# Modulated transformer-style block: branch mixers, projection, and Strassen-Winograd gated feed-forward

A Trainium2 kernel in Tile, and a series of changes to it. Each change is traced through the code, then its result is given.

The kernel normalises and modulates 1024 sequence tokens and 8 single-step tokens, runs convolution, gating, pooling and projection branches, then a gated feed-forward built from seven block products. The large fp32 products are each three TensorE matmuls on high and low parts (`mm3`) accumulating in a PSUM bank, which VectorE or ScalarE empties. Large SBUF tiles live in the pool `big`, one buffer per tag; `slot` takes a tag name from `free` and `drop` gives it back. Python generators in `sides` are advanced by `step()` and so interleave normalisation, operand preparation and stores with the main loops. The framework orders engines by the tiles they read and write, and a tile waits for a slot of its tag at its first write.

## The inputs

The reference program's inputs, by name, type and shape:

~~~text
x_prompt: float32 [1, 1024, 1024]
x_sample: float32 [8, 1, 1024]
c_prompt: float32 [1, 1024]
c_sample: float32 [8, 1024]
state_conv_a: float32 [1, 8, 30, 256]
state_pool_b: float32 [1, 8, 15, 256]
state_conv_d: float32 [1, 8, 2, 256]
w_ada: float32 [1, 1024, 6144]
b_ada: float32 [1, 6144]
g_pre_mix: float32 [1, 1024]
g_post_mix: float32 [1, 1024]
w_in: float32 [1, 1024, 2048]
conv_a_w: float32 [1, 31, 256]
conv_a_b: float32 [1, 256]
ln_a_g: float32 [1, 256]
ln_a_b: float32 [1, 256]
pool_w: float32 [1, 4, 64, 64]
pool_scale: float32 [1, 256]
ln_c_g: float32 [1, 256]
ln_c_b: float32 [1, 256]
sgu_w: float32 [1, 4, 128, 128]
sgu_b: float32 [1, 4, 128]
conv_d_w: float32 [1, 3, 256]
w_out: float32 [1, 1024, 1024]
g_pre_ffn: float32 [1, 1024]
g_post_ffn: float32 [1, 1024]
w_gate: float32 [1, 1024, 2816]
w_up: float32 [1, 1024, 2816]
w_down: float32 [1, 2816, 1024]
~~~

## The kernel

This version passes the check below. Parts that the changes do not touch are left out, as marked.

~~~python
import numpy as np
import concourse.bacc as bacc
import concourse.bass as bass
import concourse.tile as tile
from concourse import mybir
from concourse.bass_utils import run_bass_kernel_spmd
F32 = mybir.dt.float32
F32R = mybir.dt.float32r
I32 = mybir.dt.int32
AF = mybir.ActivationFunctionType
ALU = mybir.AluOpType
P = 128
D = 1024
KD = 8
SEQ = 1024
ND = 8
T = SEQ + ND
GW = 256
DFF = 2816
W = 344
NC = 3
NT = DFF // P
KH = NT // 2
CW = (256, 256, 260, 260)
CO = (0, 256, 512, 772)
CP = (256, 256, 260, 252)
CM = 260
G0 = 512
ORDER_GU = ("P1", "P6", "P5", "P7", "P2", "P3", "P4")
ORDER_DN = ("P1", "P6", "P7", "P4", "P5", "P3", "P2")
NP = 3
RMS_EPS = 1e-6
LN_EPS = 1e-5
VB, VGPRE, VGPOST, VGFFN, VGPF = 0, 48, 56, 64, 72
VCAW, VCAB, VLAG, VLAB, VPS, VCDW, VINVW, VEPS, VW00, VB0 = 80, 142, 144, 146, 148, 150, 156, 158, 159, 161
NV = 163
IN_ORDER = [2, 0, 3, 1]
def build(nc, tc, a, o, dr):
    from contextlib import ExitStack
    ctx = ExitStack()
    with ctx:
        const = ctx.enter_context(tc.tile_pool(name="const", bufs=1))
        big = ctx.enter_context(tc.tile_pool(name="big", bufs=1))
        sm = ctx.enter_context(tc.tile_pool(name="sm", bufs=2))
        pp = ctx.enter_context(tc.tile_pool(name="pp", bufs=8, space=bass.MemoryType.PSUM))
        def psum():
            return pp.tile([P, 512], F32, tag="ps", name="ps")
        tagof, keep, rings = {}, [], {}
        def bt(shape, dt, tag, name):
            t = big.tile(shape, dt, tag=tag, name=name)
            tagof[id(t)] = tag
            keep.append(t)
            return t
        def ring(nm, n=3):
            i = rings.get(nm, 0)
            rings[nm] = (i + 1) % n
            return f"{nm}{i}"
        free = []
        wrs = ["wr0", "wr1", "wr2"]
        def slot(shape, name, dt=F32):
            return bt(shape, dt, free.pop(0), name)
        def drop(*tiles):
            for t in tiles:
                free.append(tagof.pop(id(t)))
        def load(shape, src, name, tag=None):
            t = const.tile(shape, F32, name=name, tag=tag or name)
            nc.sync.dma_start(out=t, in_=src)
            return t
        sides = []
        def step():
            for g in list(sides):
                if next(g, "end") == "end":
                    sides.remove(g)
        def drain(g):
            if g in sides:
                sides.remove(g)
            for _ in g:
                pass
        def put(dst, src, n=2):
            def g():
                for _ in range(n):
                    yield
                nc.sync.dma_start(out=dst, in_=src)
            sides.append(g())
        cs = sm.tile([P, KD, 32], F32, tag="tmp", name="cs", bufs=4)
        nc.sync.dma_start(out=cs, in_=a["c"])
        xk = [big.tile([P, T], F32, tag=f"y{k}", name=f"x{k}") for k in range(KD)]
        def x_load(part):
            for k in range(KD):
                if part == 0:
                    nc.sync.dma_start(out=xk[k][:, 0:2 * W], in_=a["xa"][k])
                else:
                    nc.sync.dma_start(out=xk[k][:, 2 * W:T], in_=a["xb"][k])
# ... lines 94 to 96 left out
        ones = const.tile([P, P], F32, name="ones")
        nc.vector.memset(ones, 1.0)
        def v(i, n=1):
            return vec[:, i:i + n]
        def fetch(src, kt, n):
            raw = bt([P, kt, n], F32, wrs.pop(0), "wr")
            nc.sync.dma_start(out=raw, in_=src)
            return raw
# ... lines 105 to 115 left out
        def add_weights(src, kt=KD, n=P, tags=None, lo_eng=None):
            stream.append((src, kt, n, tags, lo_eng))
        def w_fetch():
            if stream:
                e = stream.pop(0)
                inflight.append((fetch(*e[:3]), e))
# ... lines 122 to 130 left out
        def w_next():
            if inflight or stream:
                w_split()
            w_fetch()
        def w_take():
            if not ready:
                w_next()
            return ready.pop(0)
        def mm3(out, w, x, start, stop, more=False):
            (wh, wl), (xh, xl) = w, x
            nc.tensor.matmul(out, wh, xh, start=start, stop=False, skip_group_check=more)
            nc.tensor.matmul(out, wh, xl, start=False, stop=False, skip_group_check=more)
            nc.tensor.matmul(out, wl, xh, start=False, stop=stop, skip_group_check=more)
        def cols(c):
            return slice(W * c, W * c + W)
        def npc(c):
            return W if c < 2 else W - ND
        DS = slice(W - ND, W)
        sig = sm.tile([P, KD, 32], F32, tag="tmp", name="csig", bufs=4)
        nc.scalar.activation(out=sig, in_=cs, func=AF.Sigmoid)
        csil = const.tile([P, KD, 32], F32, tag="q3", name="csil")
        nc.vector.tensor_tensor(out=csil, in0=cs, in1=sig, op=ALU.mult)
        mod = const.tile([P, 12, 4, 9], F32, name="mod")
        gmul = {}
        for nm in ("g1", "gt1", "g2", "gt2"):
            gmul[nm] = const.tile([P, KD, 9], F32, name=nm)
        def ada_fetch(s, q, start=False):
            if start:
                t = big.tile([P, 2, 4, P], F32, tag=("y8", "y9", "y11", "y13")[q] if s % 2 else f"t{q}", name="adas")
            else:
                t = bt([P, 2, 4, P], F32, wrs.pop(0), "wr")
            nc.sync.dma_start(out=t, in_=a["wada"][s, q])
            return t
        def ada_mm(acc, q, piece):
            for kk in range(2):
                k = 2 * q + kk
                for g in range(4):
                    nc.tensor.matmul(acc[32 * g:32 * g + 32, :P], csil[:, k, :], piece[:, kk, g, :], start=(k == 0), stop=(k == KD - 1))
        def ada_evac(acc, eng):
            st = sm.tile([P, P], F32, tag="ada", name="ada", bufs=1)
            (eng.copy if eng is nc.scalar else eng.tensor_copy)(out=st, in_=acc[:, :P])
            return st
        def ada_turn(st):
            tp = psum()
            nc.tensor.transpose(tp[:, :P], st, ident)
            return tp
        def ada_finish(s, st, tp=None):
            tp = tp or ada_turn(st)
            tv = tp[:, :P].rearrange("p (g r) -> p g r", g=4)[:, :, 0:9]
            nc.vector.tensor_tensor(out=mod[:, s], in0=tv, in1=v(VB + 4 * s, 4)[:, :, None].to_broadcast([P, 4, 9]), op=ALU.add)
            if s < 4:
                t0 = 2 * s
                nc.vector.scalar_tensor_tensor(out=gmul["g1"][:, t0:t0 + 2], in0=mod[:, s, 2:4], scalar=1.0,
                                               in1=v(VGPRE + t0, 2)[:, :, None].to_broadcast([P, 2, 9]), op0=ALU.add, op1=ALU.mult)
            else:
                t = s - 4
                nc.gpsimd.tensor_scalar(out=gmul["gt1"][:, t], in0=mod[:, s, 0], scalar1=v(VGPOST + t), scalar2=None, op0=ALU.mult)
                nc.gpsimd.tensor_scalar(out=gmul["g2"][:, t], in0=mod[:, s, 2], scalar1=1.0, scalar2=v(VGFFN + t),
                                        op0=ALU.add, op1=ALU.mult)
                nc.gpsimd.tensor_scalar(out=gmul["gt2"][:, t], in0=mod[:, s, 3], scalar1=v(VGPF + t), scalar2=None, op0=ALU.mult)
# ... lines 191 to 207 left out
        def sh1(k):
            return mod[:, k // 2, k % 2]
        def sh2(k):
            return mod[:, 4 + k, 1]
        def newton(vv, y, t, p, out):
# ... lines 213 to 221 left out
        def newton_step(vv, y, t, out):
            nc.vector.tensor_tensor(out=t, in0=y, in1=y, op=ALU.mult)
            nc.vector.scalar_tensor_tensor(out=t, in0=vv, scalar=-0.5, in1=t, op0=ALU.mult, op1=ALU.mult)
            nc.vector.scalar_tensor_tensor(out=out, in0=t, scalar=1.5, in1=y, op0=ALU.add, op1=ALU.mult)
        def small_rsqrt(src, n, out, scale, eps):
            m = src.shape[0]
            vv = sm.tile([P, 9], F32, tag="nv", name="nv")[:m, :n]
            y = sm.tile([P, 9], F32, tag="ny", name="ny")[:m, :n]
            t = sm.tile([P, 9], F32, tag="nt", name="nt")[:m, :n]
            p = sm.tile([P, 9], F32, tag="np", name="np")[:m, :n]
            nc.vector.tensor_scalar(out=vv, in0=src, scalar1=scale, scalar2=eps, op0=ALU.mult, op1=ALU.add)
            newton(vv, y, t, p, out)
        def wide_r(S, tag, W=W, root=True):
            ps = psum()
            nc.tensor.matmul(ps[:, :W], ones, S, start=True, stop=True)
            y = sm.tile([P, W], F32, tag="nw1", name="nw1", bufs=1)
            t = sm.tile([P, W], F32, tag="nw2", name="nw2", bufs=1)
            r = vv = const.tile([P, W], F32, tag=tag, name="r")
# ... lines 240 to 244 left out
            else:
                p = sm.tile([P, W], F32, tag="tmp", name="nw3", bufs=4)[:, :W]
# ... lines 247 to 249 left out
        def compact_r(S, n, out):
            nb = -(-n // P)
            offs = [min(P * b, n - P) for b in range(nb)]
            m9 = sm.tile([P, 9], F32, tag="ns", name="ns")
# ... lines 254 to 260 left out
            r9 = sm.tile([P, 9], F32, tag="nr", name="nr")
            small_rsqrt(m9[:, :nb], nb, r9[:, :nb], 1.0 / D, RMS_EPS)
            yield
            for b0 in range(0, nb, 4):
                ps = psum()
                w0 = 0
                for b in range(b0, min(b0 + 4, nb)):
                    dg = sm.tile([P, P], F32, tag="dg", name="dg")
# ... lines 269 to 275 left out
        def w0_fetch(q):
            w0[q] = fetch(a["w_first"][q], 2, 4 * P)
        def w0_split(q, lo_eng=None):
            hi = lo = None
            if q == 3:
                hi = big.tile([P, 2, 4 * P], F32R, tag="y14", name="w0h")
                lo = big.tile([P, 2, 4 * P], F32R, tag="y15", name="w0l")
            w0[q] = split(w0[q], 2, 4 * P, hi, lo, lo_eng=lo_eng)
        def first_w(j):
            return lambda k: tuple(t[:, k % 2, P * j:P * j + P] for t in w0[k // 2])
        for j, n in enumerate(IN_ORDER):
            w_in[n] = first_w(j)
        def tile_w(w):
            return lambda k: (w[0][:, k], w[1][:, k])
        rx = big.tile([P, 2 * W], F32, tag="y12", name="rx")
        Sx = big.tile([P, 2 * W], F32, tag="y10", name="Sx")
        def x_stat(S, cl, sq_tile, eng):
            for k in range(KD):
                if k == 0:
# ... lines 295 to 299 left out
        def rx_out(dst):
            return lambda ps, t0, n: nc.scalar.copy(out=dst[:, t0:t0 + n], in_=ps[:, :n])
        st_pieces = {}
        def next_slice(s):
            w0_fetch(s)
            for q in range(4):
                st_pieces[s, q] = ada_fetch(s, q, True)
        next_slice(0)
        x_stat(Sx, slice(0, 2 * W), lambda k: big.tile([P, 2 * W], F32, tag=f"y{13 if k % 2 else 11}", name="sqx"), nc.vector)
        comp = compact_r(Sx, 2 * W, rx_out(rx))
        next(comp)
        hh = [big.tile([P, T], F32R, tag=f"h{k}", name=f"hh{k}") for k in range(KD)]
        hl = [big.tile([P, T], F32R, tag=f"h{8 + k}", name=f"hl{k}") for k in range(KD)]
        yt = {}
        def modulate(src, G, S, r, hi, lo, k, c):
            for _ in modulate_steps(src, G, S, r, hi, lo, k, c):
                pass
        def modulate_steps(src, G, S, r, hi, lo, k, c):
            n0 = npc(c)
            tmp = sm.tile([P, W], F32, tag="tmp", name="tmp", bufs=4)
# ... lines 320 to 325 left out
            if c == 2:
                td = sm.tile([P, ND], F32, tag="td", name="td", bufs=2)
# ... lines 328 to 340 left out
        def hx(k, c):
            return hh[k][:, cols(c)], hl[k][:, cols(c)]
        def h_tiles(k2, c):
            gs = [h_tile(k, c) for k in k2]
            for g in gs:
                next(g)
            for g in gs:
                next(g, None)
        def h_tile(k, c):
            return modulate_steps(xk[k][:, cols(c)], gmul["g1"], sh1, rx[:, cols(c)] if c < 2 else rx2, hh[k][:, cols(c)], hl[k][:, cols(c)], k, c)
        def ks(s):
            return 2 * s, 2 * s + 1
        acc = psum()
        for q in range(4):
            ada_mm(acc, q, st_pieces.pop((0, q)))
        w0_split(0)
        st = ada_evac(acc, nc.scalar)
        next_slice(1)
        next(comp)
# ... lines 360 to 362 left out
        ada_finish(0, st, tp)
        for c in range(2):
            h_tiles(ks(0), c)
        for key in accs:
            first[key] = psum()
        for s in range(4):
            for j, (n, c) in enumerate(accs):
                for k in ks(s):
                    mm3(first[n, c][:, :W], w_in[n](k), hx(k, c), k == 0, k == KD - 1)
                if s == 2 and j == 5:
                    Sx2 = sm.tile([P, W], F32, tag="nw1", name="Sx2", bufs=1)
                    x_stat(Sx2, slice(2 * W, T), lambda k: sm.tile([P, W], F32, tag="tmp", name="sqx", bufs=4), nc.vector)
                    rx2 = const.tile([P, W], F32, tag="p3", name="rx2")
# ... lines 376 to 378 left out
                if s < 3:
                    if j == 0:
                        w0_split(s + 1)
                        acc = psum()
                    for q in ((0, 1, 2, 3), (0, 1, 2), (0, 1, 2))[s] if j == 1 else (3,) if j == 3 and s else ():
                        ada_mm(acc, q, st_pieces.pop((s + 1, q)))
                    if j == (3 if s else 1):
                        st = ada_evac(acc, nc.scalar)
                    if j == (4 if s else 2):
                        ada_finish(s + 1, st)
# ... lines 389 to 407 left out
        def ytiles(k, th, tl):
            yt[k] = (bt([P, 2, G0], F32R, th, f"ya{k}"), bt([P, 2, T - G0], F32R, tl, f"yb{k}"))
        def y_parts(k, t0, t1):
            for g, (b0, b1) in enumerate(((0, G0), (G0, T))):
                s0, s1 = max(t0, b0), min(t1, b1)
                if s0 < s1:
                    yield yt[k][g][:, 0, s0 - b0:s1 - b0], yt[k][g][:, 1, s0 - b0:s1 - b0], slice(s0 - t0, s1 - t0)
        def y_split(k, src, tk, lo_eng=None):
            for hi, lo, s in y_parts(k, tk.start, tk.stop):
                nc.scalar.copy(out=hi, in_=src[:, s])
                (lo_eng or nc.vector).tensor_tensor(out=lo, in0=src[:, s], in1=hi.bitcast(F32), op=ALU.subtract)
        za, ca = {}, {}
        state = {}
        sg = {}
        def a_start(i):
            za[i] = big.tile([P, 30 + SEQ], F32, tag=f"y{12 + i}", name=f"za{i}")
            nc.gpsimd.memset(za[i][:, 0:30], 0.0)
            sg[i] = big.tile([P, T], F32, tag=f"t{i}", name="sg")
        def gate(i):
            def fn(ps, c):
                nc.scalar.activation(out=sg[i][:, cols(c)], in_=ps[:, :W], func=AF.Sigmoid)
            return fn
        def value(i):
            def fn(ps, c):
                n0 = npc(c)
                nc.vector.tensor_tensor(out=za[i][:, 30 + W * c:30 + W * c + n0], in0=ps[:, :n0], in1=sg[i][:, W * c:W * c + n0], op=ALU.mult)
                if c == 2:
                    nc.vector.tensor_tensor(out=sta[:, i, :, 30], in0=ps[:, DS], in1=sg[i][:, SEQ:T], op=ALU.mult)
            return fn
        def conv_a(per):
            for i in range(2):
                acc = ca[i] = big.tile([P, T], F32, tag=f"y{14 + i}", name=f"ca{i}")
                nc.vector.tensor_scalar(out=acc[:, :SEQ], in0=za[i][:, 0:SEQ], scalar1=v(VCAW + 31 * i), scalar2=v(VCAB + i),
                                        op0=ALU.mult, op1=ALU.add)
                for j in range(1, 31):
                    nc.vector.scalar_tensor_tensor(out=acc[:, :SEQ], in0=za[i][:, j:j + SEQ], scalar=v(VCAW + 31 * i + j),
                                                   in1=acc[:, :SEQ], op0=ALU.mult, op1=ALU.add)
                    if (j - 1) % per[i] == per[i] - 1:
                        yield
                nc.sync.dma_start(out=o["nap"][:, i], in_=za[i][:, SEQ:SEQ + 30])
            nc.sync.dma_start(out=o["nas"], in_=sta[:, :, :, 1:31])
            for i in range(2):
                t = sm.tile([P, ND, 31], F32, tag="nrm", name="cad", bufs=4)
                nc.gpsimd.tensor_tensor(out=t, in0=sta[:, i], in1=v(VCAW + 31 * i, 31)[:, None, :].to_broadcast([P, ND, 31]), op=ALU.mult)
                nc.vector.tensor_reduce(out=ca[i][:, SEQ:T], in_=t, axis=mybir.AxisListType.X, op=ALU.add)
                nc.vector.tensor_scalar(out=ca[i][:, SEQ:T], in0=ca[i][:, SEQ:T], scalar1=v(VCAB + i), scalar2=None, op0=ALU.add)
            yield
            for i in range(2):
                ytiles(i, f"y{12 + i}", f"t{4 + i}")
            nrm = ln_a((0, 1, 2, 3))
            yield from pause(3)
            ln_a_back((0, 1, 2, 3), nrm)
            state["a0"] = True
            yield
            nrm = ln_a((4, 5, 6, 7))
            yield from pause(3)
            ln_a_back((4, 5, 6, 7), nrm)
            yield
            nrm = ln_a((8,))
            yield from pause(5)
            ln_a_back((8,), nrm)
        def pause(n):
            for _ in range(n):
                yield
        def ln_a(grp):
            ng = len(grp)
            m = P if grp[0] < 8 else ND
            mv = sm.tile([P, 4, 2], F32, tag="mv", name="mv")
            rs = sm.tile([P, 4], F32, tag="rs", name="rs")
# ... lines 477 to 484 left out
            for j, b in enumerate(grp):
                st = sm.tile([P, 6], F32, tag="bst", name="bst")
# ... lines 487 to 490 left out
            for j, b in enumerate(grp):
                nr = sm.tile([P, GW], F32, tag="nrm", name="nrm", bufs=4)
# ... lines 493 to 509 left out
        def c_start():
            for j in range(2):
                vn[j] = big.tile([P, 4, GW], F32, tag=f"t{2 + j}", name=f"vn{j}")
        def v_units(wv):
            for grp in ((0, 1, 2, 3), (4,), (5, 6, 7), (8,)):
                ng = len(grp)
                m = P if grp[0] < 8 else ND
                mv = sm.tile([P, 4, 2], F32, tag="mv", name="mv")
                rs = sm.tile([P, 4], F32, tag="rs", name="rs")
                pss = []
                for j, b in enumerate(grp):
# ... lines 521 to 528 left out
                    st = sm.tile([P, 6], F32, tag="bst", name="bst")
# ... lines 530 to 533 left out
                for j, b in enumerate(grp):
                    if b == 8:
                        vds[0] = sm.tile([P, GW], F32, tag="nrm", name="vd", bufs=4)[:ND]
# ... lines 537 to 540 left out
        def uu(i):
            def fn(ps, c):
                if c == 0:
                    cu[i] = big.tile([P, T], F32, tag=f"t{i}", name=f"cu{i}")
                nc.scalar.copy(out=cu[i][:, cols(c)], in_=ps[:, :W])
            return fn
        def sgu(i):
            ytiles(4 + i, f"y{8 + 2 * i}", f"y{9 + 2 * i}")
            for hb in range(2):
# ... lines 550 to 555 left out
                t = const.tile([P, 4, P], F32, tag="p3", name="sgt")
# ... lines 557 to 559 left out
                if hb == 1:
                    ps = psum()
                    nc.tensor.transpose(ps[:, :ND], vds[0][:, P * i:P * i + P], ident[:ND, :ND])
                    td = sm.tile([P, ND], F32, tag="td", name="td", bufs=2)
# ... lines 564 to 568 left out
        def bb(i):
            def fn(ps, c):
                if c == 0:
                    zb[i] = big.tile([P, 16 + SEQ], F32, tag="y3" if i else "y0", name="z")
# ... lines 573 to 578 left out
        def pool(i):
            z = zb[i]
            put(o["nbp"][:, i], z[:, SEQ + 1:SEQ + 16], 1)
            sa = big.tile([P, 16 + SEQ], F32, tag="y1", name="sa")
            sb = big.tile([P, 16 + SEQ], F32, tag="t0" if i else "y2", name="sb")
# ... lines 584 to 597 left out
            sd = sm.tile([P, ND], F32, tag="td", name="td", bufs=2)
# ... lines 599 to 601 left out
            t16 = sm.tile([P, 16], F32, tag="t16", name="t16")
# ... lines 603 to 618 left out
        def dc(i):
            def fn(ps, c):
                if c == 0:
                    zd[i] = big.tile([P, 2 + SEQ], F32, tag="t3" if i else "t1", name="zd")
# ... lines 623 to 628 left out
        def dh(i):
            def fn(ps, c):
                n0 = npc(c)
                sl = zd[i][:, 2 + W * c:2 + W * c + n0]
                nc.vector.tensor_tensor(out=sl, in0=ps[:, :n0], in1=sl, op=ALU.mult)
                if c == 2:
                    nc.vector.tensor_tensor(out=std[:, i, :, 2], in0=ps[:, DS], in1=std[:, i, :, 2], op=ALU.mult)
            return fn
        def conv_d(i):
            cd[i] = big.tile([P, T], F32, tag="t0" if i else "t2", name="cd")
# ... lines 639 to 646 left out
        def db(i):
            def fn(ps, c):
                if c == 0:
                    ytiles(6 + i, f"y{2 * i}", f"y{2 * i + 1}")
                sl = cd[i][:, cols(c)]
                nc.vector.tensor_tensor(out=sl, in0=ps[:, :W], in1=sl, op=ALU.mult)
                y_split(6 + i, sl, cols(c))
            return fn
# ... lines 655 to 694 left out
        for idx, (n, fn) in enumerate(order):
# ... lines 696 to 701 left out
            for c in range(NC):
# ... lines 703 to 709 left out
                elif c == 0:
                    w_split()
                    if n == 10:
                        w_split()
                elif c == 1:
                    w_fetch()
            if n in (6, 7):
                sides.append(sgu(n - 6))
            if n in (4, 5):
                sides.append(pools[n - 4])
            if n in (14, 15):
                sides.append(conv_d(n - 14))
        while "a0" not in state:
            step()
        wo = []
        def wo_tile(n):
            while len(wo) <= n:
                wo.append(w_take())
            return wo[n]
        V = nc.vector
        BL = (("P1", "P2"), ("B12", "P3"))
        def room(n):
            while len(free) < n:
                yield
        def compact(S, w, wait=4):
            offs = [min(P * b, w - P) for b in range(-(-w // P))]
            nb = len(offs)
            m9 = sm.tile([P, 9], F32, tag="ns", name="ns")
            ps = psum()
            for b, t0 in enumerate(offs):
                nc.tensor.matmul(ps[:, P * b:P * b + P], S[:, t0:t0 + P], ones, start=True, stop=True)
            V.tensor_copy(out=m9[:, :nb], in_=ps[:, :P * nb].rearrange("p (b j) -> p b j", j=P)[:, :, 0])
            r9 = sm.tile([P, 9], F32, tag="nr", name="nr")
            small_rsqrt(m9[:, :nb], nb, r9[:, :nb], 1.0 / D, RMS_EPS)
            dg = sm.tile([P, 3, P], F32, tag="tmp", name="dg", bufs=4)
            for b in range(nb):
                V.tensor_scalar(out=dg[:, b], in0=ident, scalar1=r9[:, b:b + 1], scalar2=None, op0=ALU.mult)
            yield from pause(wait)
            ps = psum()
            for b, t0 in enumerate(offs):
                skip = P * b - t0
                nc.tensor.matmul(ps[:, t0 + skip:t0 + P], ones, dg[:, b, skip:], start=True, stop=True)
            return ps
        def sq_tile(Q, src, n):
            nc.scalar.activation(out=Q[:, n if n < 2 else 2 + n % 2], in_=src, func=AF.Square)
        def sq_add(Q, n, eng):
            if n % 2 and n > 1:
                eng.tensor_tensor(out=Q[:, 0:2], in0=Q[:, 0:2], in1=Q[:, 2:4], op=ALU.add)
            if n == KD - 1:
                eng.tensor_tensor(out=Q[:, 0], in0=Q[:, 0], in1=Q[:, 1], op=ALU.add)
        def squares(Q, halves, eng, each=1):
            for n2 in range(4):
                nc.scalar.activation(out=Q[:, 0:2] if n2 == 0 else Q[:, 2:4], in_=halves[n2 // 2][:, 2 * (n2 % 2):2 * (n2 % 2) + 2], func=AF.Square)
                sq_add(Q, 2 * n2 + 1, eng)
                yield from pause(each)
        def times_r(out, x, r, w):
            V.tensor_tensor(out=out, in0=x, in1=r[:, None, :w].to_broadcast([P, 4, w]), op=ALU.mult)
        hB, TB = {}, {}
        def split_t(g, p, src, eng):
            yield from room(2)
            w = src.shape[-1]
            hi, lo = slot([P, 4, w], f"th{p}", F32R), slot([P, 4, w], f"tl{p}", F32R)
            nc.scalar.copy(out=hi, in_=src)
            yield
            yield
            eng.tensor_tensor(out=lo, in0=src, in1=hi.bitcast(F32), op=ALU.subtract)
            TB[g, p] = (hi, lo)
        def norm(c, m, Q):
            g, j, w, n0 = c // 2, c % 2, CW[c], CP[c]
            last = c == 3
            yield from room(2)
            x = [slot([P, 4, w], "xt") for _ in range(2)]
            for i in range(2):
                nc.sync.dma_start(out=x[i], in_=a[f"xg{g}"][j, :, 4 * i:4 * i + 4])
            yield from pause(2 if last else 4)
            r = yield from compact(Q[:, 0], w)
            for i in range(2):
                times_r(m[i], m[i], r, w)
                (V if last and i else nc.gpsimd).tensor_tensor(out=m[i], in0=m[i], in1=x[i], op=ALU.add)
                yield
            drop(*x)
            yield
            yield from squares(Q, m, V)
            for i in range(2):
                nc.sync.dma_start(out=dr["x", c, i], in_=m[i])
            yield from pause(3 if last else 6)
            r = yield from compact(Q[:, 0], w)
            drop(Q)
            yield from room(2)
            h = hB[c] = [slot([P, 4, w], f"h{c}") for _ in range(2)]
            for i in range(2):
                times_r(h[i], m[i], r, w)
                for n in range(4):
                    k = 4 * i + n
                    nc.scalar.activation(out=h[i][:, n, :n0], in_=h[i][:, n, :n0], func=AF.Identity, scale=gmul["g2"][:, k, 0:1], bias=sh2(k)[:, 0:1])
                if last:
                    hd = h[i][:, :, n0:]
                    nc.gpsimd.tensor_tensor(out=hd, in0=hd, in1=gmul["g2"][:, 4 * i:4 * i + 4, 1:9], op=ALU.mult)
                    nc.gpsimd.tensor_tensor(out=hd, in0=hd, in1=mod[:, 4 + 4 * i:8 + 4 * i, 1, 1:9], op=ALU.add)
                yield
            drop(*m)
            for i in range(2):
                yield from split_t(g, BL[j][i], h[i], nc.gpsimd if i else V)
        def t_sums(g):
            (b11, b21), (b12, b22) = hB.pop(2 * g), hB.pop(2 * g + 1)
            yield from room(1)
            t1 = slot([P, 4, CW[2 * g]], "t1")
            V.tensor_tensor(out=t1, in0=b12, in1=b11, op=ALU.subtract)
            yield
            V.tensor_tensor(out=b11, in0=b22, in1=t1, op=ALU.subtract)
            yield from split_t(g, "P6", b11, nc.gpsimd)
            yield from split_t(g, "P5", t1, V)
            drop(t1)
            V.tensor_tensor(out=b12, in0=b22, in1=b12, op=ALU.subtract)
            drop(b22)
            yield from split_t(g, "P7", b12, nc.gpsimd)
            drop(b12)
# ... lines 827 to 832 left out
        MS = [m for k in range(KH) for m in (k, k + KH)]
        SB, PB, raws = {}, {}, {}
        def s_fetch(m):
            yield from room(2)
            raws[m] = [slot([P, 2, 4 * P], "wraw") for _ in range(2)]
            for t, nm in zip(raws[m], ("w_gate", "w_up")):
                nc.sync.dma_start(out=t.rearrange("p b (k n) -> p (b k) n", n=P), in_=a[nm][m])
        def split_s(name, src, eng):
            yield from room(1)
            t = slot([P, 2, 4 * P], name, F32R)
            nc.scalar.copy(out=t[:, 0], in_=src)
            eng.tensor_tensor(out=t[:, 1], in0=src, in1=t[:, 0].bitcast(F32), op=ALU.subtract)
            return t
# ... lines 846 to 855 left out
        def s_build(i):
# ... lines 857 to 861 left out
            s1, s2, s3, s4 = (const.tile([P, 4 * P], F32, tag=f"p{q}", name="ssum") for q in range(4))
            def first(p, src, eng):
                SB[m, p] = yield from split_s(f"s{p}", src, eng)
                yield from pause(2)
# ... lines 866 to 880 left out
        KO = (4, 5, 2, 3, 6, 7, 0, 1)
        free.extend(["t0", "t1", "t2", "t3", "h0", "h1", "h14", "h15"])
        w_next()
        for c in range(4):
# ... lines 885 to 890 left out
            Q = slot([P, 4, w], "sq")
            held = {}
            def out_mm(n, part):
                if n not in held:
                    held[n] = psum()
                o0 = (c % 2) * w
                for i, k in list(enumerate(KO))[part]:
                    x = yt[k][c // 2]
                    mm3(held[n][:, :w], tile_w(wo_tile(n))(k), (x[:, 0, o0:o0 + w], x[:, 1, o0:o0 + w]), i == 0, i == KD - 1)
            for n in range(KD):
                if c == 0 and n == 0:
# ... lines 902 to 904 left out
                    out_mm(0, slice(6, KD))
                elif c == 0 and n == 1:
                    out_mm(1, slice(6, KD))
                else:
# ... lines 909 to 911 left out
                step()
                ps = held.pop(n)
                if c == 0:
                    w_next()
                sq_tile(Q, ps[:, :w], n)
                G = gmul["gt1"]
                nc.scalar.mul(out=m[n // 4][:, n % 4, :n0], in_=ps[:, :n0], mul=G[:, n, 0:1])
                if c == 3:
                    V.tensor_tensor(out=m[n // 4][:, n % 4, n0:], in0=ps[:, n0:w], in1=G[:, n, 1:9], op=ALU.mult)
                    drop(*wo[n])
                sq_add(Q, n, V if c == 3 else nc.gpsimd)
            if c % 2:
                drop(*(yt[k][c // 2] for k in range(KD)))
            sides.append(norm(c, m, Q))
            if c == 2:
                def builders():
                    yield from pause(6)
                    for i in range(NP):
                        yield from plain_build(i)
                sides.append(builders())
        ev, at = {}, {}
        def act_tile(m):
            if m not in at:
                at[m] = slot([P, 2, 2, CM], "act")
                nc.gpsimd.memset(at[m][:, :, 0, CW[0]:], 0.0)
            return at[m]
        def wait_for(*keys):
            for d, k in keys:
                while k not in d:
                    step()
        def plain_unit(m, c):
# ... lines 943 to 948 left out
            for r in range(2):
# ... lines 950 to 955 left out
                if r == 0:
                    sg = sm.tile([P, CM], F32, tag="nrm", name="sg", bufs=4)[:, :w]
                    nc.scalar.activation(out=sg, in_=bank[0][:, :w], func=AF.Silu)
            V.tensor_tensor(out=t[:, j, g, :w], in0=bank[1][:, :w], in1=sg, op=ALU.mult)
        def gu_mm(bank, m, p, g, start):
            s, (th, tl) = SB[m, p], TB[g, p]
            for k in range(4):
                mm3(bank[:, :CW[2 * g]], (s[:, 0, P * k:P * k + P], s[:, 1, P * k:P * k + P]), (th[:, k], tl[:, k]), start and k == 0, k == 3, not start)
        def gu_unit(m, p, g):
            w = CW[2 * g]
            if p == "P1":
                ev[m, g] = e = {}
                e["s1"] = sm.tile([P, CM], F32, tag="nrm", name="s1", bufs=4)[:, :w]
                e["u2"] = sm.tile([P, W], F32, tag="tmp", name="u2", bufs=4)[:, :w]
                e["u3"] = const.tile([P, CM], F32, tag=f"q{g}", name="u3")[:, :w]
                e["sg"] = const.tile([P, CM], F32, tag=f"q{2 + g}", name="sg")[:, :w]
# ... lines 972 to 996 left out
        def pair_store(k):
            t0, t1 = at.pop(k), at.pop(k + KH)
            yield
            nc.sync.dma_start(out=dr["a", k], in_=t0[:, 0])
            nc.sync.dma_start(out=dr["b", k], in_=t1)
            yield from room(2)
            ts = [slot([P, 2, 2, CM], "tsum") for _ in range(2)]
            f2 = lambda x: x.rearrange("p g n -> p (g n)")
            B11, B12, B21, B22 = f2(t0[:, 0]), f2(t0[:, 1]), f2(t1[:, 0]), f2(t1[:, 1])
            T1, T2, T3, T4 = f2(ts[0][:, 0]), f2(ts[0][:, 1]), f2(ts[1][:, 0]), f2(ts[1][:, 1])
            for out, x, y in ((T1, B12, B11), (T2, B22, T1), (T3, B22, B12), (T4, B21, T2)):
                V.tensor_tensor(out=out, in0=x, in1=y, op=ALU.subtract)
                yield
                yield
            drop(t0, t1)
            for i in range(2):
                nc.sync.dma_start(out=dr["t", k][:, 2 * i:2 * i + 2], in_=ts[i])
            drop(*ts)
            stored.add(k)
            yield from down_sums(k)
# ... lines 1017 to 1031 left out
        def sums():
            for g, key in ((0, (1, "P2")), (1, (1, "P3"))):
                while key not in TB:
                    yield
                yield from t_sums(g)
        steps = [(p, k) for p in ORDER_DN for k in range(KH)]
        raw, S2, T2 = {}, {}, {}
        SSRC = {"P6": 1, "P7": 2, "P5": 0, "P3": 3}
        TSRC = {"P1": ("a", None), "P6": ("t", 1), "P7": ("t", 2), "P4": ("t", 3), "P5": ("t", 0), "P3": ("b", 1), "P2": ("b", 0)}
# ... lines 1041 to 1059 left out
        def d_low(i):
            k, x, s, t = part.pop(i)
            V.tensor_tensor(out=t[:, 1], in0=x[:, 1], in1=t[:, 0].bitcast(F32), op=ALU.subtract)
            (V if k % 2 else nc.gpsimd).tensor_tensor(out=s[:, 1], in0=x[:, 0, :512], in1=s[:, 0].bitcast(F32), op=ALU.subtract)
            drop(x)
            S2[i], T2[i] = s, t
        def d_mm(bank, i, mp, g, start, stop, more=False):
            s, t, w = S2[i], T2[i], CW[2 * g]
            mm3(bank[:, :w], (s[:, 0, P * mp:P * mp + P], s[:, 1, P * mp:P * mp + P]), (t[:, 0, CM * g:CM * g + w], t[:, 1, CM * g:CM * g + w]), start, stop, more)
# ... lines 1069 to 1103 left out
        for i in range(NP, NT):
            m = MS[i]
            last = i + 1 == NT
            while not free:
                step()
            act_tile(m)
            if last:
                sides.append(fd)
            for j, p in enumerate(ORDER_GU):
                for g in range(2):
                    wait_for((SB, (m, p)), (TB, (g, p)))
                    gu_unit(m, p, g)
                    if j == 0 and g == 0 and not last:
                        sides.append(s_build(i + 1))
                    if last:
                        drop(*TB.pop((g, p)))
                    step()
                drop(SB.pop((m, p)))
            if m >= KH:
                sides.append(pair_store(m - KH))
        C = {}
        GT = gmul["gt2"]
        def final(c, lo, hi, wait, ends=False):
            w, n0 = CW[c], CP[c]
            yield from room(3)
            x1 = [slot([P, 4, w], "x1") for _ in range(2)]
            for i in range(2):
                nc.sync.dma_start(out=x1[i], in_=dr["x", c, i])
            Q = slot([P, 4, w], "sq")
            yield from squares(Q, (lo, hi), V, 0)
            for i, t in enumerate((lo, hi)):
                for n in range(4):
                    nc.scalar.mul(out=t[:, n, :n0], in_=t[:, n, :n0], mul=GT[:, 4 * i + n, 0:1])
                if c == 3:
                    nc.gpsimd.tensor_tensor(out=t[:, :, n0:], in0=t[:, :, n0:], in1=GT[:, 4 * i:4 * i + 4, 1:9], op=ALU.mult)
            yield from pause(wait)
            r = yield from compact(Q[:, 0], w, 3)
            drop(Q)
            for i, t in enumerate((lo, hi)):
                times_r(t, t, r, w)
                yield
                nc.gpsimd.tensor_tensor(out=x1[i], in0=x1[i], in1=t, op=ALU.add)
            yield
            for i in range(2):
                yield
                nc.sync.dma_start(out=o[f"y{c // 2}"][c % 2, i], in_=x1[i])
            drop(*x1, lo, hi)
        BANK = {"P1": "X", "P6": "Y", "P7": "Y", "P4": "Y", "P5": "W", "P3": "W"}
        for p in ORDER_DN[:-1]:
            first = p in ("P1", "P6", "P5")
            if first:
                banks = [psum() for _ in range(8)]
            nm = {"P1": "s1", "P6": "u2", "P7": "u3", "P4": "c21", "P5": "u3", "P3": "u2"}[p]
            for k in range(KH):
                i = now[0]
                while i not in S2:
                    step()
                for u in range(8):
                    g, q = u // 4, u % 4
                    w = CW[2 * g]
                    d_mm(banks[u], i, q, g, first and k == 0, k == KH - 1, not first)
                    if k == KH - 1:
                        if q == 0 and p in ("P1", "P6", "P7", "P4"):
                            while not free:
                                step()
                            C[nm, g] = slot([P, 4, w], nm)
                        ps, dst = banks[u][:, :w], C[nm, g][:, q]
                        if p == "P1":
                            if q % 2:
# ... lines 1173 to 1175 left out
                        else:
                            V.tensor_tensor(out=dst, in0=ps, in1=dst if p in ("P5", "P3") else C["s1", g][:, q], op=ALU.add)
                    if u == 3:
                        now[0] = i
                        step()
                now[0] = i + 1
                drop(S2.pop(i), T2.pop(i))
                step()
            if p == "P4":
                LEAD[0] = 14
        sides.append(final(3, C["u2", 1], C["u3", 1], 5))
        base = now[0]
        banks = [psum() for _ in range(4)]
        for k in range(KH):
            while base + k not in S2:
                step()
            w = CW[2]
            for q in range(4):
                d_mm(banks[q], base + k, q, 1, k == 0, k == KH - 1)
                if k == KH - 1:
                    V.tensor_tensor(out=C["s1", 1][:, q], in0=banks[q][:, :w], in1=C["s1", 1][:, q], op=ALU.add)
            if k == 3:
                sides.append(final(1, C["u2", 0], C["u3", 0], 6))
            step()
        sides.append(final(2, C["s1", 1], C["c21", 1], 3))
        w = CW[0]
        while len(free) < 3:
            step()
        x1 = [slot([P, 4, w], "x1") for _ in range(2)]
        for i in range(2):
            nc.sync.dma_start(out=x1[i], in_=dr["x", 0, i])
        Q = slot([P, 4, w], "sq")
        c21 = C["c21", 0]
        for q in range(4):
            ps = psum()
            for k in range(KH):
                d_mm(ps, base + k, q, 0, k == 0, k == KH - 1)
                if k in (3, 7):
                    step()
            s1 = C["s1", 0][:, q]
            V.tensor_tensor(out=s1, in0=ps[:, :w], in1=s1, op=ALU.add)
            if q == 0:
                for n in range(4):
                    sq_tile(Q, c21[:, n], n)
                    sq_add(Q, n, nc.gpsimd)
                    nc.scalar.mul(out=c21[:, n], in_=c21[:, n], mul=GT[:, 4 + n, 0:1])
            sq_tile(Q, s1, 4 + q)
            sq_add(Q, 4 + q, V)
            nc.scalar.mul(out=s1, in_=s1, mul=GT[:, q, 0:1])
            if q < 3:
                step()
        while sides:
            step()
        r = None
        gen = compact(Q[:, 0], w, 0)
        try:
            while True:
                next(gen)
        except StopIteration as e:
            r = e.value
        fl = (C["s1", 0], c21)
        for i in (1, 0):
            for j in range(2):
                t = fl[i][:, 2 * j:2 * j + 2]
                V.tensor_tensor(out=t, in0=t, in1=r[:, None, :w].to_broadcast([P, 2, w]), op=ALU.mult)
                (V if j else nc.gpsimd).tensor_tensor(out=x1[i][:, 2 * j:2 * j + 2], in0=x1[i][:, 2 * j:2 * j + 2], in1=t, op=ALU.add)
                nc.sync.dma_start(out=o["y0"][0, i, :, 2 * j:2 * j + 2], in_=x1[i][:, 2 * j:2 * j + 2])
def _layout(inp):
# ... lines 1244 to 1289 left out
    def st(nm, n):
        s = np.zeros((P, 2, ND, n), np.float32)
        s[..., :n - 1] = f(nm)[0].reshape(ND, n - 1, 2, P).transpose(3, 2, 0, 1)
        return s
# ... lines 1294 to 1301 left out
OUTS = {"y0": (2, 2, P, 4, CW[0]), "y1": (2, 2, P, 4, CW[2]), "nap": (P, 2, 30), "nbp": (P, 2, 15), "ndp": (P, 2, 2), "nas": (P, 2, ND, 30),
        "nbs": (P, 2, ND, 15), "nds": (P, 2, ND, 2), "nv": (ND, GW)}
def kernel(**inputs):
    arrays = _layout(inputs)
    nc = bacc.Bacc("TRN2", target_bir_lowering=False, num_devices=1, dynamic_dma_scratch_size=1024)
    a = {k: nc.dram_tensor(f"in_{k}", w.shape, F32, kind="ExternalInput").ap() for k, w in arrays.items()}
    o = {k: nc.dram_tensor(f"out_{k}", s, F32, kind="ExternalOutput").ap() for k, s in OUTS.items()}
    dr = {}
    for c in range(4):
        for i in range(2):
            dr["x", c, i] = nc.dram_tensor(f"x1_{c}_{i}", (P, 4, CW[c]), F32, kind="Internal").ap()
    for k in range(KH):
        dr["a", k] = nc.dram_tensor(f"a_{k}", (P, 2, CM), F32, kind="Internal").ap()
        dr["s", k] = nc.dram_tensor(f"s_{k}", (P, 4, 4 * P), F32, kind="Internal").ap()
        dr["b", k] = nc.dram_tensor(f"b_{k}", (P, 2, 2, CM), F32, kind="Internal").ap()
        dr["t", k] = nc.dram_tensor(f"t_{k}", (P, 4, 2, CM), F32, kind="Internal").ap()
# ... lines 1318 to 1327 left out
~~~

## The check

Each version is built for the chip and then run in the instruction-level simulator with its race detector on. The run must end, and the outputs must be finite and agree with the reference within bounds. A version can fail by a data race (a PSUM bank conflict among them), a semaphore race, a deadlock, NaN or inf, wrong values, a read of memory that it has not written, or a refusal by the build. The simulator fills memory that was never written with NaN and refuses most reads of bytes that still belong to an earlier tile. Tile gives a tile its slot at its first write; tiles of one tag take their slots in the order in which the code first writes them, while other ready work may be reordered; a deadlock over slots is found when the kernel is built.

## Change 1, to the kernel above

~~~diff
--- before.py
+++ after.py
@@ -42,9 +42,14 @@
         const = ctx.enter_context(tc.tile_pool(name="const", bufs=1))
         big = ctx.enter_context(tc.tile_pool(name="big", bufs=1))
         sm = ctx.enter_context(tc.tile_pool(name="sm", bufs=2))
-        pp = ctx.enter_context(tc.tile_pool(name="pp", bufs=8, space=bass.MemoryType.PSUM))
+        pp = ctx.enter_context(tc.tile_pool(name="pp", bufs=1, space=bass.MemoryType.PSUM))
         def psum():
-            return pp.tile([P, 512], F32, tag="ps", name="ps")
+            return pp.tile([P, 512], F32, tag="ps", name="ps", bufs=6)
+        def psum_two():
+            return pp.tile([P, 1024], F32, tag="pc", name="pc", bufs=1)
+        def psum_eight():
+            two = psum_two()
+            return [psum() for _ in range(6)] + [two[:, :512], two[:, 512:]]
         tagof, keep, rings = {}, [], {}
         def bt(shape, dt, tag, name):
             t = big.tile(shape, dt, tag=tag, name=name)
@@ -436,12 +441,13 @@
             return fn
         def conv_a(per):
             for i in range(2):
-                acc = ca[i] = big.tile([P, T], F32, tag=f"y{14 + i}", name=f"ca{i}")
-                nc.vector.tensor_scalar(out=acc[:, :SEQ], in0=za[i][:, 0:SEQ], scalar1=v(VCAW + 31 * i), scalar2=v(VCAB + i),
+                ca[i] = big.tile([P, T], F32, tag=f"y{14 + i}", name=f"ca{i}")
+                acc = psum_two()
+                nc.vector.tensor_scalar(out=acc, in0=za[i][:, 0:SEQ], scalar1=v(VCAW + 31 * i), scalar2=v(VCAB + i),
                                         op0=ALU.mult, op1=ALU.add)
                 for j in range(1, 31):
-                    nc.vector.scalar_tensor_tensor(out=acc[:, :SEQ], in0=za[i][:, j:j + SEQ], scalar=v(VCAW + 31 * i + j),
-                                                   in1=acc[:, :SEQ], op0=ALU.mult, op1=ALU.add)
+                    nc.vector.scalar_tensor_tensor(out=acc if j < 30 else ca[i][:, :SEQ], in0=za[i][:, j:j + SEQ],
+                                                   scalar=v(VCAW + 31 * i + j), in1=acc, op0=ALU.mult, op1=ALU.add)
                     if (j - 1) % per[i] == per[i] - 1:
                         yield
                 nc.sync.dma_start(out=o["nap"][:, i], in_=za[i][:, SEQ:SEQ + 30])
@@ -1152,7 +1158,7 @@
         for p in ORDER_DN[:-1]:
             first = p in ("P1", "P6", "P5")
             if first:
-                banks = [psum() for _ in range(8)]
+                banks = psum_eight()
             nm = {"P1": "s1", "P6": "u2", "P7": "u3", "P4": "c21", "P5": "u3", "P3": "u2"}[p]
             for k in range(KH):
                 i = now[0]
~~~

The change splits the PSUM pool into six one-bank `ps` slots and one two-bank `pc` slot, runs the `conv_a` accumulation in `pc`, and builds the down-projection banks with `psum_eight`. Two things are to be checked: whether the `pc` slot is free each time `conv_a` or `psum_eight` first writes it, and whether six `ps` slots cover every bank open at once, including those of `first`.

Six one-bank `ps` slots and one two-bank `pc` slot make eight banks. Each `acc = psum_two()` in `conv_a` is last read by its tap 30, before the next `i` writes its own. `psum_eight` is called after `while "a0" not in state:`, and `state["a0"] = True` follows both tap loops, so `pc` is free each time.

`for key in accs:` still opens one `ps` bank per entry. `rx2`, which `h_tile` reads, is made under `if s == 2 and j == 5:`, so `accs` has six entries or more. `mm3` stops a group at `k == KD - 1`, reached only in pass 3, and six slots stay held until then.

In pass 0 `acc` and `tp` come and go. The tile that then finds no slot is a further entry's first `mm3` in pass 0 or, with six entries, the `acc` of pass 1. The six banks' last matmuls need `hh[6]`, hence `mod[:, 3]`, hence the `acc` opened in pass 2. That `acc` stands behind the waiting tile in its tag, and the waiting tile needs one of the six slots: the circle is closed.

Verdict: it deadlocks.

Result: the version deadlocked.

~~~text
DeadlockException: Deadlock detected!
Tile ps_286 (needed by I-402, InstMatmult from kernel.py::146) is waiting for a slot of tag 'ps' (without tag= or offset=, a tile's tag is its name) of pool 'pp' (bufs=6); all of that tag's slots are held by ps_280, ps_281, ps_282, ps_283, ps_284, ps_285.
Tile wr_887 (needed by I-888, InstDMACopy from kernel.py::108) is waiting for a slot of tag 'wr0' of pool 'big' (bufs=1); all of that tag's slots are held by wr_364.
If the tiles on a line above must be live at the same time, raise bufs= for their tag or give some of them another tag.
  line 1324, in kernel: with tile.TileContext(nc) as tc:
~~~

## Change 2, to the kernel above

~~~diff
--- before.py
+++ after.py
@@ -731,7 +731,7 @@
         def room(n):
             while len(free) < n:
                 yield
-        def compact(S, w, wait=4):
+        def compact(S, w, wait=3):
             offs = [min(P * b, w - P) for b in range(-(-w // P))]
             nb = len(offs)
             m9 = sm.tile([P, 9], F32, tag="ns", name="ns")
@@ -781,7 +781,7 @@
             x = [slot([P, 4, w], "xt") for _ in range(2)]
             for i in range(2):
                 nc.sync.dma_start(out=x[i], in_=a[f"xg{g}"][j, :, 4 * i:4 * i + 4])
-            yield from pause(2 if last else 4)
+            yield from pause(3)
             r = yield from compact(Q[:, 0], w)
             for i in range(2):
                 times_r(m[i], m[i], r, w)
@@ -792,7 +792,7 @@
             yield from squares(Q, m, V)
             for i in range(2):
                 nc.sync.dma_start(out=dr["x", c, i], in_=m[i])
-            yield from pause(3 if last else 6)
+            yield from pause(4)
             r = yield from compact(Q[:, 0], w)
             drop(Q)
             yield from room(2)
@@ -801,7 +801,7 @@
                 times_r(h[i], m[i], r, w)
                 for n in range(4):
                     k = 4 * i + n
-                    nc.scalar.activation(out=h[i][:, n, :n0], in_=h[i][:, n, :n0], func=AF.Identity, scale=gmul["g2"][:, k, 0:1], bias=sh2(k)[:, 0:1])
+                    V.tensor_scalar(out=h[i][:, n, :n0], in0=h[i][:, n, :n0], scalar1=gmul["g2"][:, k, 0:1], scalar2=sh2(k)[:, 0:1], op0=ALU.mult, op1=ALU.add)
                 if last:
                     hd = h[i][:, :, n0:]
                     nc.gpsimd.tensor_tensor(out=hd, in0=hd, in1=gmul["g2"][:, 4 * i:4 * i + 4, 1:9], op=ALU.mult)
@@ -915,8 +915,10 @@
                     w_next()
                 sq_tile(Q, ps[:, :w], n)
                 G = gmul["gt1"]
-                nc.scalar.mul(out=m[n // 4][:, n % 4, :n0], in_=ps[:, :n0], mul=G[:, n, 0:1])
-                if c == 3:
+                if c < 3:
+                    nc.scalar.mul(out=m[n // 4][:, n % 4], in_=ps[:, :w], mul=G[:, n, 0:1])
+                else:
+                    V.tensor_scalar(out=m[n // 4][:, n % 4, :n0], in0=ps[:, :n0], scalar1=G[:, n, 0:1], scalar2=None, op0=ALU.mult)
                     V.tensor_tensor(out=m[n // 4][:, n % 4, n0:], in0=ps[:, n0:w], in1=G[:, n, 1:9], op=ALU.mult)
                     drop(*wo[n])
                 sq_add(Q, n, V if c == 3 else nc.gpsimd)
@@ -1123,27 +1125,45 @@
                 sides.append(pair_store(m - KH))
         C = {}
         GT = gmul["gt2"]
-        def final(c, lo, hi, wait, ends=False):
-            w, n0 = CW[c], CP[c]
-            yield from room(3)
+        Qs = {}
+        def half(c, t, i):
+            n0 = CP[c]
+            if c not in Qs:
+                yield from room(1)
+                Q = Qs[c] = slot([P, 4, CW[c]], "sq")
+                nc.scalar.activation(out=Q, in_=t, func=AF.Square)
+                yield
+                yield
+                V.tensor_tensor(out=Q[:, 0:2], in0=Q[:, 0:2], in1=Q[:, 2:4], op=ALU.add)
+            else:
+                Q = Qs[c]
+                yield from room(1)
+                q = slot([P, 4, CW[c]], "sq")
+                nc.scalar.activation(out=q, in_=t, func=AF.Square)
+                V.tensor_tensor(out=q[:, 0:2], in0=q[:, 0:2], in1=q[:, 2:4], op=ALU.add)
+                V.tensor_tensor(out=Q[:, 0:2], in0=Q[:, 0:2], in1=q[:, 0:2], op=ALU.add)
+                V.tensor_tensor(out=Q[:, 0], in0=Q[:, 0], in1=Q[:, 1], op=ALU.add)
+                drop(q)
+            for n in range(4):
+                nc.scalar.mul(out=t[:, n, :n0], in_=t[:, n, :n0], mul=GT[:, 4 * i + n, 0:1])
+            if c == 3:
+                nc.gpsimd.tensor_tensor(out=t[:, :, n0:], in0=t[:, :, n0:], in1=GT[:, 4 * i:4 * i + 4, 1:9], op=ALU.mult)
+        def final(c, lo, hi, eng):
+            w = CW[c]
+            yield from room(2)
             x1 = [slot([P, 4, w], "x1") for _ in range(2)]
             for i in range(2):
                 nc.sync.dma_start(out=x1[i], in_=dr["x", c, i])
-            Q = slot([P, 4, w], "sq")
-            yield from squares(Q, (lo, hi), V, 0)
-            for i, t in enumerate((lo, hi)):
-                for n in range(4):
-                    nc.scalar.mul(out=t[:, n, :n0], in_=t[:, n, :n0], mul=GT[:, 4 * i + n, 0:1])
-                if c == 3:
-                    nc.gpsimd.tensor_tensor(out=t[:, :, n0:], in0=t[:, :, n0:], in1=GT[:, 4 * i:4 * i + 4, 1:9], op=ALU.mult)
-            yield from pause(wait)
+            yield from half(c, lo, 0)
+            yield from pause(3)
+            Q = Qs.pop(c)
             r = yield from compact(Q[:, 0], w, 3)
             drop(Q)
             for i, t in enumerate((lo, hi)):
                 times_r(t, t, r, w)
-                yield
-                nc.gpsimd.tensor_tensor(out=x1[i], in0=x1[i], in1=t, op=ALU.add)
-            yield
+                for b in range(2):
+                    eng.tensor_tensor(out=x1[i][:, 2 * b:2 * b + 2], in0=x1[i][:, 2 * b:2 * b + 2], in1=t[:, 2 * b:2 * b + 2], op=ALU.add)
+                yield
             for i in range(2):
                 yield
                 nc.sync.dma_start(out=o[f"y{c // 2}"][c % 2, i], in_=x1[i])
@@ -1182,8 +1202,11 @@
                 drop(S2.pop(i), T2.pop(i))
                 step()
             if p == "P4":
-                LEAD[0] = 14
-        sides.append(final(3, C["u2", 1], C["u3", 1], 5))
+                LEAD[0] = 13
+                sides.extend([half(0, C["c21", 0], 1), half(2, C["c21", 1], 1)])
+            elif p == "P5":
+                sides.extend([half(3, C["u3", 1], 1), half(1, C["u3", 0], 1)])
+        sides.append(final(3, C["u2", 1], C["u3", 1], nc.gpsimd))
         base = now[0]
         banks = [psum() for _ in range(4)]
         for k in range(KH):
@@ -1194,12 +1217,12 @@
                 d_mm(banks[q], base + k, q, 1, k == 0, k == KH - 1)
                 if k == KH - 1:
                     V.tensor_tensor(out=C["s1", 1][:, q], in0=banks[q][:, :w], in1=C["s1", 1][:, q], op=ALU.add)
-            if k == 3:
-                sides.append(final(1, C["u2", 0], C["u3", 0], 6))
+            if k == 2:
+                sides.append(final(1, C["u2", 0], C["u3", 0], nc.gpsimd))
             step()
-        sides.append(final(2, C["s1", 1], C["c21", 1], 3))
+        sides.append(final(2, C["s1", 1], C["c21", 1], V))
         w = CW[0]
-        while len(free) < 3:
+        while len(free) < 2:
             step()
         x1 = [slot([P, 4, w], "x1") for _ in range(2)]
         for i in range(2):
~~~

The change retunes pauses, moves some scaling from ScalarE to VectorE, and moves part of `final`'s squaring and `GT` scaling into earlier `half` side generators that share `Qs`. Two things are to be checked: whether each half of a chunk, `C["c21", 0]` included, is squared into its sum and scaled by `GT` exactly once, and whether `free` holds enough tags wherever `slot` is called.

After `P4`, `half(0, C["c21", 0], 1)` enters `sides`; `P5` and `P3` call `step()` at least 44 times, enough to finish it. It squares the raw rows into `Qs[0]` and multiplies them by `GT[:, 4 * i + n, 0:1]` with `i` 1. For chunks 1 to 3, `final` adds the other half and takes `Qs.pop(c)`, so each half counts once. No later line reads `Qs[0]`.

The tail makes its own `Q = slot([P, 4, w], "sq")`. At `q == 0` it squares the already scaled `c21[:, n]` into it and multiplies those rows by `GT[:, 4 + n, 0:1]` again. The sum behind `r` holds squares of scaled values, and `c21` carries GT twice.

On tags, 15 from the two `free.extend` calls, 16 from `wo` and 16 from `yt` make 47. After the `k` loop, `final(3, ...)` has ended, and `S2` and `T2` hold 22, `C` six, `Qs` two, `final(1, ...)` two. Fifteen are free, so the three `slot` calls behind `while len(free) < 2:` succeed. The kernel runs and stores wrong values for chunk 0 in `o["y0"]`.

Verdict: it gives wrong values.

Result: the version gave wrong values.

~~~text
output 0 (1, 1024, 1024): relative error 2.739e-01 (under 2e-2 is asked for); farthest at (0, 81, 567): 17.032655715942383 for -6.460994720458984
output 1 (8, 1, 1024): relative error 7.182e-07 (under 2e-2 is asked for); farthest at (1, 0, 194): -2.296696186065674 for -2.296689510345459
output 2 (1, 1, 30, 256): relative error 7.014e-07 (under 2e-2 is asked for); farthest at (0, 0, 19, 221): 2.291829824447632 for 2.291834592819214
output 3 (1, 1, 15, 256): relative error 5.926e-07 (under 2e-2 is asked for); farthest at (0, 0, 3, 209): 2.4959535598754883 for 2.4959566593170166
output 4 (1, 1, 2, 256): relative error 9.021e-07 (under 2e-2 is asked for); farthest at (0, 0, 0, 14): 4.041138172149658 for 4.041127681732178
[cut]
~~~

## Change 3, to the kernel above

This one passes the check and is taken as given; a later change starts from it.

~~~diff
--- before.py
+++ after.py
@@ -42,9 +42,14 @@
         const = ctx.enter_context(tc.tile_pool(name="const", bufs=1))
         big = ctx.enter_context(tc.tile_pool(name="big", bufs=1))
         sm = ctx.enter_context(tc.tile_pool(name="sm", bufs=2))
-        pp = ctx.enter_context(tc.tile_pool(name="pp", bufs=8, space=bass.MemoryType.PSUM))
+        pp = ctx.enter_context(tc.tile_pool(name="pp", bufs=1, space=bass.MemoryType.PSUM))
         def psum():
-            return pp.tile([P, 512], F32, tag="ps", name="ps")
+            return pp.tile([P, 512], F32, tag="ps", name="ps", bufs=6)
+        def psum_two():
+            return pp.tile([P, 1024], F32, tag="pc", name="pc", bufs=1)
+        def psum_eight():
+            two = psum_two()
+            return [psum() for _ in range(6)] + [two[:, :512], two[:, 512:]]
         tagof, keep, rings = {}, [], {}
         def bt(shape, dt, tag, name):
             t = big.tile(shape, dt, tag=tag, name=name)
@@ -363,8 +368,9 @@
         ada_finish(0, st, tp)
         for c in range(2):
             h_tiles(ks(0), c)
-        for key in accs:
-            first[key] = psum()
+        two = psum_two()
+        for key, bank in zip(accs, [psum() for _ in range(5)] + [two[:, :512], two[:, 512:]]):
+            first[key] = bank
         for s in range(4):
             for j, (n, c) in enumerate(accs):
                 for k in ks(s):
@@ -1152,7 +1158,7 @@
         for p in ORDER_DN[:-1]:
             first = p in ("P1", "P6", "P5")
             if first:
-                banks = [psum() for _ in range(8)]
+                banks = psum_eight()
             nm = {"P1": "s1", "P6": "u2", "P7": "u3", "P4": "c21", "P5": "u3", "P3": "u2"}[p]
             for k in range(KH):
                 i = now[0]
~~~

## Change 4, on top of change 3

~~~diff
--- before.py
+++ after.py
@@ -442,12 +442,13 @@
             return fn
         def conv_a(per):
             for i in range(2):
-                acc = ca[i] = big.tile([P, T], F32, tag=f"y{14 + i}", name=f"ca{i}")
-                nc.vector.tensor_scalar(out=acc[:, :SEQ], in0=za[i][:, 0:SEQ], scalar1=v(VCAW + 31 * i), scalar2=v(VCAB + i),
+                ca[i] = big.tile([P, T], F32, tag=f"y{14 + i}", name=f"ca{i}")
+                acc = psum_two()
+                nc.vector.tensor_scalar(out=acc, in0=za[i][:, 0:SEQ], scalar1=v(VCAW + 31 * i), scalar2=v(VCAB + i),
                                         op0=ALU.mult, op1=ALU.add)
                 for j in range(1, 31):
-                    nc.vector.scalar_tensor_tensor(out=acc[:, :SEQ], in0=za[i][:, j:j + SEQ], scalar=v(VCAW + 31 * i + j),
-                                                   in1=acc[:, :SEQ], op0=ALU.mult, op1=ALU.add)
+                    nc.vector.scalar_tensor_tensor(out=acc if j < 30 else ca[i][:, :SEQ], in0=za[i][:, j:j + SEQ],
+                                                   scalar=v(VCAW + 31 * i + j), in1=acc, op0=ALU.mult, op1=ALU.add)
                     if (j - 1) % per[i] == per[i] - 1:
                         yield
                 nc.sync.dma_start(out=o["nap"][:, i], in_=za[i][:, SEQ:SEQ + 30])
~~~

The change makes `conv_a` accumulate its taps in a `psum_two` tile and write `ca[i]` only at the last tap. Two things are to be checked: whether the single `pc` slot passes from the `first` accumulators through both `conv_a` tiles to `psum_eight` without a circular wait, and whether `ca[i][:, :SEQ]` holds the full 31-tap sum before anything reads it.

`pc` is written in turn by the `first` banks in its halves, `conv_a` with `i` 0, `conv_a` with `i` 1, and three `psum_eight` lists. The `first` halves end with pass 3 and are emptied by projection functions; `gate` and `value` read `ps` and `sg`, never `ca`, so no emptying waits for `conv_a`. Tap 30 is the last access to each `acc` and precedes the next `i`. The lists come after `while "a0" not in state:`, which both tap loops precede, and each is read out before the next is written. Every wait points backwards.

`acc` has 1024 columns, exactly `SEQ`. The first instruction writes tap 0 with the bias, `j` 1 to 29 add in place, and `j` 30 adds its product and writes `ca[i][:, :SEQ]`: 31 taps. Of the tensor inputs only `in1` lies in PSUM, within the one PSUM tensor input that the Trainium skill's page "PSUM — Partial Sum Buffer" allows a VectorE instruction. `ln_a((0, 1, 2, 3))` stands after both loops; the lines between touch `ca[i]` only in `[:, SEQ:T]`. Readers find the full sum.

Verdict: it passes the check.

Result: the version passed the check.

## Change 5, on top of change 4

~~~diff
--- before.py
+++ after.py
@@ -1159,7 +1159,7 @@
         for p in ORDER_DN[:-1]:
             first = p in ("P1", "P6", "P5")
             if first:
-                banks = psum_eight()
+                banks = [psum() for _ in range(8)]
             nm = {"P1": "s1", "P6": "u2", "P7": "u3", "P4": "c21", "P5": "u3", "P3": "u2"}[p]
             for k in range(KH):
                 i = now[0]
~~~

The change takes the eight down-projection banks from `psum()` again instead of `psum_eight`, leaving the `ps` and `pc` tags as they are. Two things are to be checked: whether the `ps` tag can hold all banks that accumulate together across the `k` loop, and whether the remaining `psum_two` tiles, of `first` and `conv_a`, still take and release the `pc` slot in order.

`KH` is 11 and `ps` has six slots. At `k == 0`, `for u in range(8)` starts eight banks. The list opened for `P6` serves `P7` and `P4` too, so its banks stay open for 33 steps. Units 0 to 5 take the six slots; the first `d_mm` of unit 6 finds none, and unit 7 stands behind it.

A slot returns only after a bank's `P4` matmuls, which need the operands of all 33 steps. No step's `s` and `t` are released before units 6 and 7 have read them. They take 4096 and at least 4160 bytes, so 33 steps need 272,448 bytes per partition, against the 229,376 that the Trainium skill's page "SBUF — State Buffer" gives. `big` has one buffer per tag, so a later operand waits for a tag whose tile waits for unit 6, and unit 6 waits for a bank: the circle is closed.

`pc` still passes from the `first` halves to `conv_a`'s two tiles, each done at tap 30. Its two banks then lie unused while the `ps` tag is short by two.

Verdict: it deadlocks.

Result: the version deadlocked.

~~~text
DeadlockException: Deadlock detected!
Tile ps_9821 (needed by I-9841, InstMatmult from kernel.py::146) is waiting for a slot of tag 'ps' (without tag= or offset=, a tile's tag is its name) of pool 'pp' (bufs=6); all of that tag's slots are held by ps_9815, ps_9816, ps_9817, ps_9818, ps_9819, ps_9820.
Tile dt_10123 (needed by I-10124, InstTensorCopy from kernel.py::1064) is waiting for a slot of tag 'h2' of pool 'big' (bufs=1); all of that tag's slots are held by dt_9567.
Tile draw_10141 (needed by I-10142, InstDMACopy from kernel.py::1055) is waiting for a slot of tag 'h15' of pool 'big' (bufs=1); all of that tag's slots are held by ds_9594.
If the tiles on a line above must be live at the same time, raise bufs= for their tag or give some of them another tag.
  line 1325, in kernel: with tile.TileContext(nc) as tc:
~~~
